# A change to a kernel

A Trainium2 kernel in Tile. Each change is traced through the code before it is run; then its result is given, and at the end why.

## The inputs

From the reference program:

~~~python
D_MODEL = 1024
BATCH = 1
SEQ = 256
DEPTH = 2
GRID_W = 64
CTX_LEN = 256
D_FF = 2816
N_MOD = 9
N_BRANCH = 3
FOURIER_GROUPS = 4
FOURIER_CH = 64
RET_HEADS = 6
RET_QK = 32
RET_V = 64
RET_CHUNK = 128
DIFF_HEADS = 6
DIFF_QK = 32
DIFF_V = 64
Q_BLOCK = 128
ROPE_BASE = 10000.0
EPS = 1e-6
F_W = FOURIER_GROUPS * FOURIER_CH
RET_QW = RET_HEADS * RET_QK
RET_VW = RET_HEADS * RET_V
DIFF_QW = DIFF_HEADS * 2 * DIFF_QK
DIFF_VW = DIFF_HEADS * DIFF_V
D_IN = F_W + 2 * RET_QW + 2 * RET_VW + 2 * DIFF_QW + DIFF_VW + N_BRANCH * D_MODEL
kernel_name = "hybrid_fourier_retention_diffattn_dit"
_drawn_inputs = setup_inputs
def setup_inputs(seed: int = 0) -> dict:
    key = jax.random.key(seed)
    ks = jax.random.split(key, 20)
    f32 = jnp.float32
    def nrm(k, shape, scale):
        return jax.random.normal(k, shape, f32) * scale
    base_logit = jnp.log(2.0 ** (5.0 + jnp.arange(RET_HEADS, dtype=f32)) - 1.0)
    return {
        "x": nrm(ks[0], (BATCH, SEQ, D_MODEL), 1.0),
        "c": nrm(ks[1], (BATCH, D_MODEL), 1.0),
        "ctx": nrm(ks[2], (BATCH, CTX_LEN, D_MODEL), 1.0),
        "c_ctx": nrm(ks[3], (D_MODEL,), 1.0),
        "w_ada": nrm(ks[4], (DEPTH, D_MODEL, N_MOD * D_MODEL), 0.5 * D_MODEL ** -0.5),
        "b_ada": nrm(ks[5], (DEPTH, N_MOD * D_MODEL), 0.02),
        "norm_g": 1.0 + nrm(ks[6], (DEPTH, 3, D_MODEL), 0.02),
        "ffn_w1": nrm(ks[7], (DEPTH, 2, D_MODEL, D_FF), D_MODEL ** -0.5),
        "ffn_w3": nrm(ks[8], (DEPTH, 2, D_MODEL, D_FF), D_MODEL ** -0.5),
        "ffn_w2": nrm(ks[9], (DEPTH, 2, D_FF, D_MODEL), D_FF ** -0.5),
        "w_in": nrm(ks[10], (DEPTH, D_MODEL, D_IN), D_MODEL ** -0.5),
        "ret_decay_logit": base_logit + nrm(ks[11], (DEPTH, 2, RET_HEADS), 0.01),
        "diff_lambda": nrm(ks[12], (DEPTH, 4, DIFF_QK), 0.1),
        "diff_subln": 1.0 + nrm(ks[13], (DEPTH, DIFF_V), 0.02),
        "w_branch_f": nrm(ks[14], (DEPTH, F_W, D_MODEL), F_W ** -0.5),
        "w_branch_r": nrm(ks[15], (DEPTH, RET_VW, D_MODEL), RET_VW ** -0.5),
        "w_branch_d": nrm(ks[16], (DEPTH, DIFF_VW, D_MODEL), DIFF_VW ** -0.5),
        "w_out": nrm(ks[17], (DEPTH, D_MODEL, D_MODEL), D_MODEL ** -0.5),
        "final_g": 1.0 + nrm(ks[18], (D_MODEL,), 0.02),
    }
def setup_inputs(seed=0):
    import zlib
    import numpy as np
    out = dict(_drawn_inputs(seed))
    spreads = {}
    factors = {'norm_g': 5.538, 'diff_subln': 26.972, 'final_g': 8.547}
    for name, (base, spread) in spreads.items():
        noise = np.random.default_rng([zlib.crc32(name.encode()), seed]).standard_normal(out[name].shape)
        drawn = base * np.exp(spread * noise) if base else spread * noise
        out[name] = jnp.asarray(drawn.astype(out[name].dtype))
    for name, factor in factors.items():
        out[name] = (out[name] * factor).astype(out[name].dtype)
    return out
~~~

## The kernel

This version passes the check below. Parts that the changes do not touch are left out, as marked.

~~~python
import math
from contextlib import ExitStack
from itertools import zip_longest
import numpy as np
import concourse.bass as bass
import concourse.tile as tile
from concourse import mybir
from concourse._compat import with_exitstack
F32 = mybir.dt.float32
F32R = mybir.dt.float32r
AF = mybir.ActivationFunctionType
ALU = mybir.AluOpType
AX = mybir.AxisListType
P = 128
D = 1024
KD = D // P
L = 256
NTOK = 2 * L
DEPTH = 2
DFF = 2816
KF = DFF // P
NMOD = 9
GRID_W = 64
HEADS = 6
QK = 32
DV = 64
EPS = 1e-6
SCALE = QK ** -0.5
O_F, O_RQ, O_RK, O_RV, O_RG, O_DQ, O_DK, O_DV, O_GT = 0, 256, 448, 640, 1024, 1408, 1792, 2176, 2560
def _constants():
# ... lines 31 to 33 left out
    def swap(half):
        m = np.zeros((P, P), f32)
        for p in range(P):
            m[p ^ half, p] = 1.0
        return m
    out["k_perm"] = np.stack([swap(16), swap(8)], 1)
    def inv(dim):
        return (10000.0 ** (-(np.arange(0, dim, 2, dtype=f32) / f32(dim)).astype(np.float64))).astype(f32)
# ... lines 42 to 56 left out
    for g in range(2):
        s = slice(64 * g, 64 * g + 64)
        cc[s, 0, s] = np.cos(ph)
        cc[s, 1, s] = np.sin(ph)
# ... lines 61 to 67 left out
def dit_kernel(ctx: ExitStack, tc: tile.TileContext, I: dict, out: bass.AP):
    nc = tc.nc
    v, s, te, gp, sy = nc.vector, nc.scalar, nc.tensor, nc.gpsimd, nc.sync
    const = ctx.enter_context(tc.tile_pool(name="const", bufs=1))
    xp = ctx.enter_context(tc.tile_pool(name="xp", bufs=1))
    hp = ctx.enter_context(tc.tile_pool(name="hp", bufs=1))
    wr = ctx.enter_context(tc.tile_pool(name="wr", bufs=4))
    wh = ctx.enter_context(tc.tile_pool(name="wh", bufs=4))
    sm = ctx.enter_context(tc.tile_pool(name="sm", bufs=2))
    ps = ctx.enter_context(tc.tile_pool(name="ps", bufs=2, space=bass.MemoryType.PSUM))
    def psum(name):
        return ps.tile([P, 2, 512], F32, tag="ps", name=name)
    def psum_bg(name):
        return ps.tile([P, 2, 512], F32, tag="psf", name=name)
    def cload(name, shape):
        t = const.tile(shape, F32, name=name)
        sy.dma_start(t, I[name])
        return t
    ident = cload("k_ident", [P, P])
    rows = sm.tile([P, L], F32, tag="h", name="rows")[0:72, 0:P]
# ... lines 88 to 91 left out
    ones = const.tile([P, P], F32, name="ones")
    v.memset(ones, 1.0 / D)
    bones = const.tile([P, P], F32, name="bones")
# ... lines 95 to 97 left out
    ones32 = const.tile([P, 32], F32, name="ones32")
    v.memset(ones32, 1.0)
    eps = const.tile([P, 1], F32, name="eps")
    v.memset(eps, EPS)
    X = [xp.tile([P, KD, NTOK], F32, tag="x", name="xT")]
    dram = ctx.enter_context(tc.tile_pool(name="dram", bufs=1, space=bass.MemoryType.DRAM))
    colT = const.tile([P, 72], F32, name="colT")
    pt = psum("pt_rows")
    te.transpose(pt[:, 0, 0:72], rows[0:72, :], ident[0:72, 0:72])
    v.tensor_copy(colT, pt[:, 0, 0:72])
    cs = const.tile([P, KD, 2], F32, name="cs")
# ... lines 109 to 112 left out
    for l in range(DEPTH):
        modT.append(const.tile([P, NMOD, KD, 2], F32, name=f"modT{l}"))
        biasT.append(const.tile([P, NMOD * KD], F32, name=f"biasT{l}"))
    amod = [const.tile([P, 3, KD, 2], F32, name=f"amod{l}") for l in range(DEPTH)]
    gmod = [const.tile([P, 3, KD, 2], F32, name=f"gmod{l}") for l in range(DEPTH)]
    def load_bias(l):
        br = sm.tile([P, L], F32, tag="h", name=f"brow{l}")[0:72, 0:P]
        sy.dma_start(br, I["b_ada"][l].rearrange("(k p) -> k p", p=P))
        pb = psum_bg(f"pb{l}")
        te.transpose(pb[:, 0, 0:72], br, ident[0:72, 0:72])
        v.tensor_copy(biasT[l], pb[:, 0, 0:72])
    def modulated(l, m):
        if m % 3 == 1:
            n = m // 3
            v.scalar_tensor_tensor(amod[l][:, n], modT[l][:, m], 1.0, ng[:, l, n].unsqueeze(2).to_broadcast([P, KD, 2]),
                                   op0=ALU.add, op1=ALU.mult)
        if m in (2, 5, 8):
            v.tensor_scalar_mul(gmod[l][:, (2, 8, 5).index(m)], modT[l][:, m], 0.5)
    def ada_first(l, hf, pool, c32):
        pa = psum_bg(f"pa{l}")
        for k in range(KD):
            w = wr.tile([P, 2, 512], F32, tag="wr", name="wada")
# ... lines 135 to 140 left out
        mrow = pool.tile([64, 512], F32, tag="mrow", name="mrow")
        v.tensor_copy(mrow, pa[0:64, 0, :])
        for b in range(4):
            te.transpose(pa[:, 1, b * 64:(b + 1) * 64], mrow[:, b * P:(b + 1) * P], ident[0:64, 0:64])
        k4 = slice(4 * hf, 4 * hf + 4)
        v.tensor_tensor(modT[l][:, 0:2, k4],
                        pa[:, 1, 0:256].rearrange("p (b m r) -> p m b r", b=4, m=2)[:, :, :, 0:2],
                        biasT[l][:, 0:16].rearrange("p (m k) -> p m k", m=2)[:, :, k4].unsqueeze(3)
                        .to_broadcast([P, 2, 4, 2]), ALU.add)
        v.scalar_tensor_tensor(amod[l][:, 0, k4], modT[l][:, 1, k4], 1.0,
                               ng[:, l, 0, k4].unsqueeze(2).to_broadcast([P, 4, 2]), op0=ALU.add, op1=ALU.mult)
        yield
    def ada(l, m, pool):
        acc = pool.tile([P, 2, D], F32, tag="aacc", name="aacc")
        for k in range(KD):
            w = wr.tile([P, D], F32, tag="wr", name="wada")
            sy.dma_start(w, I["w_ada"][l, k * P:(k + 1) * P, m * D:(m + 1) * D])
            for t in range(2):
                if k == 0:
                    v.tensor_scalar_mul(acc[:, t], w, cs[:, k, t:t + 1])
                else:
                    v.scalar_tensor_tensor(acc[:, t], w, cs[:, k, t:t + 1], acc[:, t], op0=ALU.mult, op1=ALU.add)
            yield
        pa = psum_bg(f"pa{l}_{m}")
        for q in range(4):
            te.matmul(pa[32 * q:32 * q + 32, 0, :], ones32, acc[:, q % 2, (q // 2) * 512:(q // 2 + 1) * 512],
                      start=True, stop=True, tile_position=(0, 32 * q))
        mrow = pool.tile([P, 512], F32, tag="mrow", name="mrow")
        v.tensor_copy(mrow, pa[:, 0, :])
        for b in range(4):
            te.transpose(pa[:, 1, b * P:(b + 1) * P], mrow[:, b * P:(b + 1) * P], ident)
        v.tensor_tensor(modT[l][:, m].rearrange("p (h b) t -> p h b t", h=2),
                        pa[:, 1, :].rearrange("p (b h t r) -> p h b t r", b=4, h=2, t=2)[:, :, :, :, 0],
                        biasT[l][:, 8 * m:8 * m + 8].rearrange("p (h b) -> p h b", h=2).unsqueeze(3)
                        .to_broadcast([P, 2, 4, 2]), ALU.add)
        modulated(l, m)
        yield
    pending = []
    def background(n):
        while n > 0 and pending:
            try:
                next(pending[0])
                n -= 1
            except StopIteration:
                pending.pop(0)
    def weave(main, fill, share):
        due = 0.0
        live = True
        for _ in main:
            due += share
            while live and due >= 1:
                due -= 1
                live = next(fill, "end") != "end"
        for _ in fill:
            pass
    def split(srcs, nk, n, own=None):
        pool, tag = own or (wh, "w")
        raw = wr.tile([P, nk, n], F32, tag="wr", name="wraw")
        o = 0
        for src in srcs:
            wd = src.shape[-1]
            sy.dma_start(raw[:, :, o:o + wd], src)
            o += wd
        if tag == "v":
            hi, lo = (pool.tile([P, 3, NTOK], F32R, tag=f"v{i}", name=x).rearrange("p a b -> p (a b)")[:, 0:nk * n]
                      .rearrange("p (k n) -> p k n", k=nk) for i, x in enumerate(("whi", "wlo")))
        else:
            hi = pool.tile([P, nk, n], F32R, tag=tag + "hi", name="whi")
            lo = pool.tile([P, nk, n], F32R, tag=tag + "lo", name="wlo")
        split_act(hi, lo, raw)
        return hi, lo
    def rowsof(w, k0, nk, c0, n):
        return w[k0 * P:(k0 + nk) * P, c0:c0 + n].rearrange("(k p) n -> p k n", p=P)
    def mm3(o, wt, k, c0, x, start, stop):
        hi, lo = wt
        xh, xl = x
        a, b = hi[:, k, c0:c0 + P], lo[:, k, c0:c0 + P]
        te.matmul(o, a, xh, start=start, stop=False)
        te.matmul(o, a, xl, start=False, stop=False)
        te.matmul(o, b, xh, start=False, stop=stop)
    def split_act(hi, lo, src):
        s.copy(hi, src)
        v.tensor_tensor(lo, src, hi.bitcast(F32), ALU.subtract)
    def rsqrt(y, t, ms):
        s.activation(y, ms, AF.Abs_reciprocal_sqrt, bias=eps)
        v.tensor_tensor(t, y, y, ALU.mult)
        v.scalar_tensor_tensor(t, ms, EPS, t, op0=ALU.add, op1=ALU.mult)
        v.tensor_scalar(t, t, -0.5, 1.5, op0=ALU.mult, op1=ALU.add)
        v.tensor_tensor(y, y, t, ALU.mult)
    class Stats:
        def __init__(self, name):
            self.name, self.n = name, [0, 0]
            self.acc = sm.tile([P, NTOK], F32, tag="acc", name=f"acc_{name}", bufs=1)
            self.rstd = sm.tile([P, NTOK], F32, tag="rstd", name=f"rstd_{name}", bufs=1)
        def add(self, k, t, close=True):
            c = slice(t * L, (t + 1) * L)
            if self.n[t] == 0:
                s.activation(self.acc[:, c], X[0][:, k, c], AF.Square)
            else:
                sq = sm.tile([P, L], F32, tag="sq", name="sq")
                s.activation(sq, X[0][:, k, c], AF.Square)
                v.tensor_tensor(self.acc[:, c], self.acc[:, c], sq, ALU.add)
            self.n[t] += 1
            if self.n[t] == KD and close:
                self.close(t)
        def close(self, t):
            c = slice(t * L, (t + 1) * L)
            ms = psum(f"ms_{self.name}{t}")[:, 0, 0:L]
            te.matmul(ms, ones, self.acc[:, c], start=True, stop=True)
            tmp = sm.tile([P, L], F32, tag="sq", name="rtmp")
            rsqrt(self.rstd[:, c], tmp, ms)
    def norm_mod(st, l, n, nt, hhi, hlo, ks=range(KD)):
        for t in range(nt // L):
            c = slice(t * L, (t + 1) * L)
            for k in ks:
                h = sm.tile([P, L], F32, tag="h", name="h")
                v.tensor_tensor(h, X[0][:, k, c], st.rstd[:, c], ALU.mult)
                s.activation(h, h, AF.Identity, scale=amod[l][:, n, k, t:t + 1], bias=modT[l][:, 3 * n, k, t:t + 1])
                split_act(hhi[:, k, c], hlo[:, k, c], h)
    def residual(gate, d, t, acc):
        c = slice(t * L, (t + 1) * L)
        v.scalar_tensor_tensor(X[0][:, d, c], acc[:, c], gate[:, d, t:t + 1], X[0][:, d, c],
                               op0=ALU.mult, op1=ALU.add)
    def product(acc, chunks, x, nt, apart=False, outer=False, tiles=2):
        xh, xl = x
        last = chunks[-1][1] + chunks[-1][2] - 1
        for c in ([slice(t * L, (t + 1) * L) for t in range(nt // L)] if apart else [slice(0, nt)]):
            for ms in ([(m,) for m in range(tiles)] if outer else [range(tiles)]):
                for wt, k0, n in chunks:
                    for k in range(n):
                        for m in ms:
                            mm3(acc[:, m, c], wt, k, m * P, (xh[:, k0 + k, c], xl[:, k0 + k, c]),
                                k0 + k == 0, k0 + k == last)
            yield
    def run(gen):
        for _ in gen:
            pass
    def new_h(name):
        return (hp.tile([P, KD, NTOK], F32R, tag="hhi", name=f"hhi_{name}"),
                hp.tile([P, KD, NTOK], F32R, tag="hlo", name=f"hlo_{name}"))
    def load(w, kt, c0, r0=0, pool=None, tags=()):
        return [(split([rowsof(w, r0 + k, min(4, kt - k), c0, 2 * P)], min(4, kt - k), 2 * P,
                       pool and (pool, tags[k // 4])), k, min(4, kt - k))
                for k in range(0, kt, 4)]
    def to_residual(w, kt, x, nt, gate, st, pool, tags, r0=0):
        for cg in range(4):
            acc = psum("py")
            last = st is not None and cg == 3
            if last:
                chunks = load(w, kt, cg * 2 * P, r0, pool, tags)
                for t, _ in enumerate(product(acc, chunks, x, nt, apart=True, outer=True)):
                    for d in range(2):
                        residual(gate, 2 * cg + d, t, acc[:, d])
                        st.add(2 * cg + d, t)
            else:
                for k in range(0, kt, 4):
                    n = min(4, kt - k)
                    wt = split([rowsof(w, r0 + k, n, cg * 2 * P, 2 * P)], n, 2 * P)
                    for i in range(n):
                        for m in range(2):
                            mm3(acc[:, m, 0:nt], wt, i, m * P, (x[0][:, k + i, 0:nt], x[1][:, k + i, 0:nt]),
                                k + i == 0, k + i == kt - 1)
                    yield
                for t in range(nt // L):
                    for d in range(2):
                        residual(gate, 2 * cg + d, t, acc[:, d])
                        if st is not None:
                            st.add(2 * cg + d, t)
    def ffn(l, f, nt, st, mods, rest=None):
        hhi, hlo = new_h(f"f{l}{f}")
        w1, w3, w2 = I["ffn_w1"][l, f], I["ffn_w3"][l, f], I["ffn_w2"][l, f]
        if rest is None:
            first = [load(w, KD, 0) for w in (w1, w3)]
            norm_mod(st, l, 2 * f, nt, hhi, hlo)
            st = Stats(f"f{l}{f}")
        with tc.tile_pool(name=f"ffn{l}{f}", bufs=1) as fp:
            steps = (ada(*m, fp) for m in mods)
            pending[:] = [x for x in steps]
            total = len(mods) * (KD + 1)
            state = [0, 0]
            def tick():
                state[0] += 1
                want = min(total, -(-total * state[0] // 56))
                background(want - state[1])
                state[1] = max(want, state[1])
            for half, (g0, g1) in enumerate(((0, 6), (6, 11))):
                nk = 2 * (g1 - g0)
                ghi = fp.tile([P, 12, NTOK], F32R, tag="ghi", name="ghi")
                glo = fp.tile([P, 12, NTOK], F32R, tag="glo", name="glo")
                for g in range(g0, g1):
                    p1, p3 = psum("p1"), psum_bg("p3")
                    if g == 0 and rest is not None:
                        for k0 in (0, 4):
                            wts = [split([rowsof(w, k0, 4, 0, 2 * P)], 4, 2 * P) for w in (w1, w3)]
                            for _ in zip(rest, range(KD if k0 == 0 else 1)):
                                pass
                            norm_mod(st, l, 2 * f, nt, hhi, hlo, range(k0, k0 + 4))
                            for acc, wt in zip((p1, p3), wts):
                                for k in range(4):
                                    for m in range(2):
                                        mm3(acc[:, m, 0:nt], wt, k, m * P, (hhi[:, k0 + k, 0:nt], hlo[:, k0 + k, 0:nt]),
                                            k0 + k == 0, k0 + k == KD - 1)
                        st = Stats(f"f{l}{f}")
                    elif g == 0:
                        for _ in zip_longest(*[product(acc, c, (hhi, hlo), nt, apart=True) for acc, c in zip((p1, p3), first)]):
                            pass
                    else:
                        for acc, w in ((p1, w1), (p3, w3)):
                            run(product(acc, load(w, KD, g * 2 * P), (hhi, hlo), nt))
                            tick()
                            tick()
                    j = slice(2 * (g - g0), 2 * (g - g0) + 2)
                    gt = fp.tile([P, 2, NTOK], F32, tag="gt", name="gt")[:, :, 0:nt]
                    s.activation(gt, p1[:, :, 0:nt], AF.Silu)
                    v.tensor_tensor(gt, gt, p3[:, :, 0:nt], ALU.mult)
                    split_act(ghi[:, j, 0:nt], glo[:, j, 0:nt], gt)
                for _ in to_residual(w2, nk, (ghi, glo), nt, gmod[l][:, f], st if half else None, fp, ("a", "b", "c"), 2 * g0):
                    tick()
        return st
    mixer_consts = {}
    def load_mixer_consts():
        mixer_consts.update(perm=cload("k_perm", [P, 2, P]), rope=cload("k_rope", [P, 4, L]),
                            dist=cload("k_dist", [P, 384]))
    lgs, lams, slns = [], [], []
    def mixer_scalars(l):
        z = sm.tile([P, 12], F32, tag="z", name="z", bufs=1)
        sy.dma_start(z, I["ret_decay_logit"][l].rearrange("a h -> (a h)").unsqueeze(0).to_broadcast([P, 12]))
        e = sm.tile([P, 12], F32, tag="z1", name="z1", bufs=1)
# ... lines 369 to 371 left out
        r = sm.tile([P, 12], F32, tag="z2", name="z2", bufs=1)
        v.tensor_scalar_add(r, e, 2.0)
        v.reciprocal(r, r)
        v.tensor_tensor(r, r, e, ALU.mult)
        r2 = sm.tile([P, 12], F32, tag="z3", name="z3", bufs=1)
        v.tensor_tensor(r2, r, r, ALU.mult)
        q = sm.tile([P, 12], F32, tag="z4", name="z4", bufs=1)
        v.memset(q, 1.0 / 17)
        for i in range(7, -1, -1):
            v.tensor_tensor(q, q, r2, ALU.mult)
            v.tensor_scalar_add(q, q, 1.0 / (2 * i + 1))
        v.tensor_tensor(q, q, r, ALU.mult)
        lg = const.tile([P, 4, 12], F32, name=f"lg{l}")
        v.tensor_scalar_min(z, z, 0.0)
        v.scalar_tensor_tensor(lg[:, 0], q, -2.0, z, op0=ALU.mult, op1=ALU.add)
        v.tensor_scalar_mul(lg[:, 1], lg[:, 0], -1.0)
        v.tensor_scalar_mul(lg[:, 2], lg[:, 0], float(L))
        lgs.append(lg)
        lv = sm.tile([P, 4, QK], F32, tag="lv", name="lv", bufs=1)
        sy.dma_start(lv, I["diff_lambda"][l].rearrange("a d -> (a d)").unsqueeze(0).to_broadcast([P, 4 * QK]))
        pr = sm.tile([P, 2, QK], F32, tag="lvp", name="lvp", bufs=1)
        v.tensor_tensor(pr, lv[:, 0:4:2], lv[:, 1:4:2], ALU.mult)
        ls = sm.tile([P, 2], F32, tag="lvs", name="lvs", bufs=1)
        v.reduce_sum(ls, pr, axis=AX.X)
        s.activation(ls, ls, AF.Exp)
        lam_init = 0.8 - 0.6 * math.exp(-0.3 * l)
        nlam = const.tile([P, 1], F32, name=f"nlam{l}")
# ... lines 399 to 401 left out
        sl = const.tile([P, 1], F32, name=f"subln{l}")
# ... lines 403 to 406 left out
    def mixer(l, nq, st):
        nt = NTOK
        nqt = nq // P
        lg, nlam, sln = lgs[l], lams[l], slns[l]
        perm, rope, dist = (mixer_consts[k] for k in ("perm", "rope", "dist"))
        hhi, hlo = new_h(f"m{l}")
        win = I["w_in"][l]
        def hx(k, n):
            return hhi[:, k, 0:n], hlo[:, k, 0:n]
        later = []
        def drain():
            while later:
                later.pop(0)()
        def proj(segs, n, evac, get=psum, apart=False):
            width = sum(wd for sg in segs for _, wd in sg)
            acc = get("pj")
# ... lines 423 to 429 left out
            def weights(c):
                return split([rowsof(win, 4 * c, 4, c0, wd) for c0, wd in runs], 4, width)
            if apart:
                chunks = [(weights(c), 4 * c, 4) for c in range(2)]
                yield
                for _ in product(acc, chunks, (hhi, hlo), n, apart=True, tiles=len(segs)):
                    yield
            else:
                for c in range(2):
                    wt = weights(c)
                    for k in range(4):
                        kk = 4 * c + k
                        for j in range(len(segs)):
                            mm3(acc[:, j, 0:n], wt, k, j * P, hx(kk, n), kk == 0, kk == KD - 1)
                    drain()
                    if c == 0:
# ... lines 446 to 449 left out
        with tc.tile_pool(name=f"mx{l}", bufs=1) as mp:
            br = [mp.tile([P, n, nq], F32, name=f"br{i}_{l}") for i, n in enumerate((2, 3, 3))]
            mixed = [None, mp.tile([P, 4, nq], F32, name=f"mixB{l}")]
            ml = ExitStack()
            mq = ml.enter_context(tc.tile_pool(name=f"mq{l}", bufs=1))
            mt = ml.enter_context(tc.tile_pool(name=f"mt{l}", bufs=2))
            def roped(dst, a, n, which, parts):
                rt = mt.tile([P, 2, L], F32, tag="rt", name="rt")
                raw, t1 = rt[:, 0], rt[:, 1]
                s.copy(raw, a[:, 0:L])
                if n > L:
                    for t, (p0, p1) in zip(dst, parts):
                        s.copy(t[0:p1 - p0, L:n], a[p0:p1, L:n])
                def rotate():
                    pp = psum_bg("pp")
                    te.matmul(pp[:, 0, 0:L], perm[:, which], raw, start=True, stop=True)
                    v.tensor_tensor(t1, raw, rope[:, 2 * which], ALU.mult)
                    v.tensor_tensor(raw, pp[:, 0, 0:L], rope[:, 2 * which + 1], ALU.mult)
                    for t, (p0, p1) in zip(dst, parts):
                        v.tensor_tensor(t[0:p1 - p0, 0:L], t1[p0:p1], raw[p0:p1], ALU.add)
                later.append(rotate)
            rqt = mq.tile([P, 2, NTOK], F32, tag="aT0", name="rq")
            rkt = mq.tile([P, 2, NTOK], F32, tag="aT1", name="rk")
            rq, rk = [rqt[:, 0], rqt[:, 1]], [rkt[:, 0], rkt[:, 1]]
            def rev(j, a):
                if j == 0:
                    roped([rq[0]], a, nq, 0, [(0, P)])
                else:
                    roped([rk[0]], a, nt, 0, [(0, P)])
            first = [proj([[(O_RQ, P)], [(O_RK, P)]], nt, rev, apart=True),
                     proj([[(O_RQ + P, 64), (O_RK + P, 64)]], nt,
                          lambda j, a: roped([rq[1], rk[1]], a, nt, 0, [(0, 64), (64, P)]), apart=True)]
            for p in first:
                next(p)
            norm_mod(st, l, 1, nt, hhi, hlo)
            st = Stats(f"m{l}")
            shared = nq > L
            if shared:
                kept = dram.tile([P, KD, NTOK], F32, name="kept")
                sy.dma_start(kept, X[0])
            for _ in zip_longest(*first):
                pass
            stacks = {}
            def stack_places():
                if shared:
                    both = xp.tile([P, KD, NTOK], F32R, tag="x", name="qk")
                    return both[:, 0:4], both[:, 4:8]
                return (mq.tile([P, 4, nq], F32R, tag="qs", name="qs", bufs=2),
                        mq.tile([P, 4, NTOK], F32R, tag="ks", name="ks", bufs=2))
            def stack(q, k, qs, ks, heads, tags):
                ENG = (v.tensor_copy, s.copy)
                n = 0
                for src, dst, lows in ((k, ks, (0, 0, 1)), (q, qs, (0, 1, 0))):
                    w, rows = dst.shape[-1], slice(0, 32 * heads)
                    part = [(mt if tags[i] == "rt" else mq).tile([P, NTOK], F32R, tag=tags[i], name=f"part{i}")[rows, 0:w]
                            for i in range(2)]
                    split_act(part[0], part[1], src[rows, 0:w])
# ... lines 507 to 513 left out
            def stacked(j, tags=("rt", "rt")):
                stacks[j] = stack_places()
                yield from stack(dq[j], dk[j], *stacks[j], 4, tags)
            def proj_tok(c0, dst):
                accs = [psum("pv"), psum_bg("pv")]
                for c in range(KD // 2):
                    hi, lo = split([rowsof(win, c * 2, 2, c0, 384)], 2, 384)
                    for j in range(4):
                        o = accs[j // 2][:, j % 2, 0:384]
                        ts = slice(j * P, (j + 1) * P)
                        for k in range(2):
                            kk = 2 * c + k
                            te.matmul(o, hhi[:, kk, ts], hi[:, k], start=(kk == 0), stop=False)
                            te.matmul(o, hhi[:, kk, ts], lo[:, k], start=False, stop=False)
                            te.matmul(o, hlo[:, kk, ts], hi[:, k], start=False, stop=(kk == KD - 1))
                    if c == 1:
                        drain()
                for j in range(4):
                    s.copy(dst[:, j], accs[j // 2][:, j % 2, 0:384])
            rv = mq.tile([P, 4, HEADS * DV], F32, tag="v0", name="rv")
            proj_tok(O_RV, rv)
            rstacks = [stack_places()]
            if shared:
                both = mp.tile([P, 4, nq], F32R, tag="mixA", name="qk2")
# ... lines 538 to 540 left out
            for i in range(2):
                run(stack(rq[i], rk[i], *rstacks[i], (4, 2)[i], ("g0", "g1")))
            dv = mq.tile([P, 4, HEADS * DV], F32, name="dv")
            proj_tok(O_DV, dv)
            dq = [mq.tile([P, nq], F32, name=f"dq{j}") for j in range(3)]
            dk = [mq.tile([P, NTOK], F32, name=f"dk{j}") for j in range(3)]
            uT, rg = br[2][:, 0:2], mixed[1][:, 0:3]
            def silu2(j, a):
                s.activation(rg[:, j], a, AF.Tanh, scale=0.5)
                v.scalar_tensor_tensor(rg[:, j], rg[:, j], 1.0, a, op0=ALU.add, op1=ALU.mult)
            def projections():
                yield from proj([[(O_DK, P)], [(O_DK + P, P)]], nt,
                                lambda j, a: roped([dk[j]], a, nt, 1, [(0, P)]), psum_bg)
                yield from proj([[(O_F, P)], [(O_F + P, P)]], nq,
                                lambda j, a: s.copy(uT[:, j, 0:nq], a), psum_bg)
                yield from proj([[(O_RG, P)], [(O_RG + P, P)]], nq,
                                silu2, psum_bg)
                yield from proj([[(O_DQ, P)], [(O_DQ + P, P)]], nq,
                                lambda j, a: roped([dq[j]], a, nq, 1, [(0, P)]), psum_bg)
                drain()
                yield from stacked(0, ("g0", "g1"))
                yield from proj([[(O_RG + 2 * P, P)]], nq,
                                lambda j, a: silu2(2, a), psum_bg)
                yield from proj([[(O_DK + 2 * P, P)]], nt,
                                lambda j, a: roped([dk[2]], a, nt, 1, [(0, P)]), psum_bg)
                yield from proj([[(O_DQ + 2 * P, P)]], nq,
                                lambda j, a: roped([dq[2]], a, nq, 1, [(0, P)]), psum_bg)
                drain()
            def fourier():
                dftc = wr.tile([P, 2, P], F32, tag="wr", name="dftc")
                sy.dma_start(dftc, I["k_dftc"])
                dftl = wr.tile([P, 2, 2, L], F32, tag="wr", name="dftl")
                sy.dma_start(dftl, I["k_dftl"])
                fa = mixed[0].rearrange("p k n -> p (k n)").rearrange("p (t a b c) -> p t a b c", t=nqt, a=2, b=2)
                for tt in range(nqt):
                    pf = psum("pf")
                    for ct in range(2):
                        te.matmul(pf[:, 0, ct * 256:(ct + 1) * 256], uT[:, ct, tt * P:(tt + 1) * P],
                                  dftc.rearrange("p a b -> p (a b)"), start=True, stop=True)
                    s.copy(fa[:, tt].rearrange("p a b c -> p (a b c)"), pf[:, 0])
                for t in range(nq // L):
                    pf = psum("pf2")
                    for ct in range(2):
                        for lt in range(2):
# ... lines 585 to 588 left out
            def readout(n, finish):
                for j in range(3):
                    o = br[n][:, j, 0:nq]
                    tmp = mt.tile([P, 2, NTOK], F32, tag="big", name="osq")
                    y, t = tmp[:, 0, 0:nq], tmp[:, 1, 0:nq]
                    s.activation(y, o, AF.Square)
                    ms = psum("po")[:, 0, 0:nq]
                    te.matmul(ms, bones, y, start=True, stop=True)
                    rsqrt(y, t, ms)
                    finish(j, o, y)
            def retention():
                for j in range(HEADS // 2):
                    masks = []
                    mask = mq.tile([P, 4, 384], F32, tag="v1", name="mask")
                    for h in (2 * j, 2 * j + 1):
                        lf, lb = slice(h, h + 1), slice(6 + h, 7 + h)
                        m1, m2 = mask[:, 2 * (h % 2)], mask[:, 2 * (h % 2) + 1]
                        m3 = mt.tile([P, NTOK], F32, tag="rt", name="m3")[:, 0:384]
                        v.tensor_scalar(m1, dist, 0.0, lg[:, 0, lf], op0=ALU.max, op1=ALU.mult)
                        v.tensor_scalar(m2, dist, 0.0, lg[:, 1, lb], op0=ALU.min, op1=ALU.mult)
                        v.tensor_tensor(m1, m1, m2, ALU.add)
                        s.activation(m1, m1, AF.Exp)
                        v.tensor_tensor(m1[:, P:2 * P], m1[:, P:2 * P], ident, ALU.add)
                        s.activation(m2, dist, AF.Exp, scale=lg[:, 0, lf], bias=lg[:, 2, lf])
                        s.activation(m3, dist, AF.Exp, scale=lg[:, 1, lb], bias=lg[:, 2, lb])
                        v.tensor_tensor(m2, m2, m3, ALU.add)
                        masks.append((m1, m2))
                    for t in range(nq // L):
                        keys = (0, 1, 2, 3) if t == 0 else (2, 3)
                        sds = []
                        for i in range(2):
                            h = 2 * j + i
                            hq, hk = rstacks[h // 4]
                            pS = psum("pS")
                            sd = mt.tile([P, 4, L], F32, tag="big", name="sd")
                            for n, jt in enumerate(keys):
                                te.matmul(pS[:, n // 2, (n % 2) * L:(n % 2 + 1) * L], hk[0:96, h % 4, jt * P:(jt + 1) * P],
                                          hq[0:96, h % 4, t * L:(t + 1) * L], start=True, stop=True)
                            for n, jt in enumerate(keys):
                                o = pS[:, n // 2, (n % 2) * L:(n % 2 + 1) * L]
                                w0 = P - P * (jt % 2)
                                mk = masks[i][0 if jt // 2 == t else 1]
                                v.scalar_tensor_tensor(sd[:, n], o, SCALE, mk[:, w0:w0 + L], op0=ALU.mult, op1=ALU.mult)
                            sds.append(sd)
                            yield
                        pO = psum("pO")
                        for n, jt in enumerate(keys):
                            for i in range(2):
# ... lines 637 to 641 left out
            def retention_out(j, o, y):
                v.tensor_tensor(y, y, rg[:, j, 0:nq], ALU.mult)
                v.scalar_tensor_tensor(o, o, 0.5, y, op0=ALU.mult, op1=ALU.mult)
            weave(retention(), projections(), 0.8 if nq > L else 1.5)
            mixed[0] = mp.tile([P, 4, nq], F32, tag="mixA", name="mixA")
            fourier()
            readout(1, retention_out)
            def attention():
                late = None
                for j in range(HEADS // 2):
                    if late is not None:
# ... lines 653 to 655 left out
                        late = None
                    if shared and j > 0:
                        yield from stacked(j)
                    qs, ks = stacks[j]
                    if not shared and j < 2:
                        yield from stacked(j + 1)
                    for t in range(nq // L):
                        k0, nk = (0, 4) if t == 0 else (2, 2)
                        aT = [mq.tile([P, 4, L], F32, tag=f"aT{i}", name=f"aT{i}") for i in range(2)]
                        for it in range(2):
                            for i in range(2):
                                ts = slice(t * L + it * P, t * L + (it + 1) * P)
                                pS = psum("pD")
                                nm = mt.tile([P, 2], F32, tag="nm", name="nm")
                                sums = mt.tile([P, 2], F32, tag="sums", name="sums")
                                ex = mt.tile([P, 2, 512], F32, tag="big", name="ex")
                                for m in range(2):
                                    te.matmul(pS[:, m, 0:nk * P], qs[0:96, 2 * i + m, ts],
                                              ks[0:96, 2 * i + m, k0 * P:(k0 + nk) * P], start=True, stop=True)
                                v.reduce_max(nm, pS[:, :, 0:nk * P], axis=AX.X)
                                v.tensor_scalar_mul(nm, nm, -SCALE)
# ... lines 677 to 679 left out
                                v.reciprocal(sums, sums)
                                v.tensor_tensor(sums[:, 1:2], sums[:, 1:2], nlam, ALU.mult)
                                v.tensor_scalar_mul(ex[:, 0, 0:nk * P], ex[:, 0, 0:nk * P], sums[:, 0:1])
                                v.scalar_tensor_tensor(ex[:, 1, 0:nk * P], ex[:, 1, 0:nk * P], sums[:, 1:2],
                                                       ex[:, 0, 0:nk * P], op0=ALU.mult, op1=ALU.add)
                                def values(j=j, t=t, it=it, i=i, k0=k0, nk=nk, ex=ex, aT=aT):
                                    pT = psum("pT")
                                    for kt in range(nk):
                                        te.transpose(pT[:, 0, kt * P:(kt + 1) * P], ex[:, 1, kt * P:(kt + 1) * P], ident)
# ... lines 689 to 692 left out
                                    def pv():
                                        for kt in range(nk):
                                            for i in range(2):
                                                h = 2 * j + i
                                                te.matmul(pT[DV * i:DV * (i + 1), 1, 0:L],
                                                          dv[:, k0 + kt, h * DV:(h + 1) * DV], aT[i][:, kt],
                                                          start=(kt == 0), stop=(kt == nk - 1),
                                                          tile_position=(0, DV * i))
                                        v.tensor_copy(br[2][:, j, t * L:(t + 1) * L], pT[:, 1, 0:L])
# ... lines 702 to 713 left out
            def attention_out(j, o, y):
                v.scalar_tensor_tensor(o, o, sln, y, op0=ALU.mult, op1=ALU.mult)
            wb = [(I["w_branch_f"][l], 2), (I["w_branch_r"][l], 3), (I["w_branch_d"][l], 3)]
            def merged(n, get, pool):
                w, nk = wb[n]
                bh = pool.tile([P, 3, NTOK], F32R, tag="v0", name="bh")[:, 0:nk, 0:nq]
                bl = pool.tile([P, 3, NTOK], F32R, tag="v1", name="bl")[:, 0:nk, 0:nq]
                split_act(bh, bl, br[n][:, :, 0:nq])
                late = None
                for d in range(0, KD, 2):
                    acc = get("pg")
                    for c in range(2):
                        wt = split([rowsof(win, 4 * c, 4, O_GT + n * D + d * P, 256)], 4, 256)
                        for k in range(4):
                            kk = 4 * c + k
                            for m in range(2):
                                mm3(acc[:, m, 0:nq], wt, k, m * P, hx(kk, nq), kk == 0, kk == KD - 1)
                            if k == 1:
                                yield
# ... lines 733 to 735 left out
                    gts = [pool.tile([P, NTOK], F32, tag=f"g{m}", name="gt")[:, 0:nq] for m in range(2)]
                    for m in range(2):
                        s.activation(gts[m], acc[:, m, 0:nq], AF.Tanh, scale=0.5)
                    wt = split([rowsof(w, 0, nk, d * P, 256)], nk, 256)
                    def branch(d=d, gts=gts, wt=wt):
                        acc = get("pb")
                        for m in range(2):
                            for k in range(nk):
                                mm3(acc[:, m, 0:nq], wt, k, m * P, (bh[:, k], bl[:, k]), k == 0, k == nk - 1)
                        for m in range(2):
                            o, gt = mixed[d // 4][:, d % 4 + m], gts[m]
                            to = o if n == 0 else gt
                            v.scalar_tensor_tensor(to, gt, 1.0, acc[:, m, 0:nq], op0=ALU.add, op1=ALU.mult)
                            if n > 0:
                                v.tensor_tensor(o, o, gt, ALU.add)
# ... lines 751 to 753 left out
            def fills():
                yield from merged(0, psum_bg, mq)
                yield from merged(1, psum_bg, mq)
# ... lines 757 to 759 left out
            if shared:
                X[0] = xp.tile([P, KD, NTOK], F32, tag="x", name="xT")
                sy.dma_start(X[0], kept)
            with tc.tile_pool(name=f"mm{l}", bufs=1) as mm:
                run(merged(2, psum_bg, mm))
                mhi = mm.tile([P, KD, NTOK], F32R, name="mhi")
                mlo = mm.tile([P, KD, NTOK], F32R, name="mlo")
# ... lines 767 to 771 left out
    st = Stats("x")
    with tc.tile_pool(name="xin", bufs=1) as xi:
        c32 = xi.tile([P, KD, 32], F32, name="c32")
        v.memset(c32, 0.0)
        v.tensor_copy(c32[:, :, 0:2], cs)
        with tc.tile_pool(name="xl", bufs=1) as xl:
            xr = [xl.tile([P, D], F32, name=f"xr{t}") for t in range(4)]
# ... lines 779 to 796 left out
        st = ffn(0, 0, NTOK, st, [(0, m) for m in range(2, 8)], ada_first(0, 1, xi, c32))
# ... lines 798 to 800 left out
    st = mixer(0, NTOK, st)
    load_bias(1)
    st = ffn(0, 1, NTOK, st, [(0, 8)] + [(1, m) for m in range(4)])
    st = ffn(1, 0, NTOK, st, [(1, m) for m in range(4, 9)])
    st = mixer(1, L, st)
    st = ffn(1, 1, L, st, [])
    with tc.tile_pool(name="outp", bufs=2) as op:
        xg = op.tile([P, KD, L], F32, name="xg")
        for k in range(KD):
            v.scalar_tensor_tensor(xg[:, k], X[0][:, k, 0:L], fg[:, k:k + 1], st.rstd[:, 0:L], op0=ALU.mult, op1=ALU.mult)
        for t in range(2):
# ... lines 812 to 814 left out
            ot = op.tile([P, D], F32, tag="ot", name="ot")
            s.copy(ot, pt.rearrange("p a b -> p (a b)"))
            sy.dma_start(out[0, t * P:(t + 1) * P, :], ot)
_INS = ["x", "c", "ctx", "c_ctx", "w_ada", "b_ada", "norm_g", "ffn_w1", "ffn_w3", "ffn_w2", "w_in",
        "ret_decay_logit", "diff_lambda", "diff_subln", "w_branch_f", "w_branch_r", "w_branch_d", "w_out", "final_g"]
def kernel(**inputs):
# ... lines 821 to 827 left out
    for name, a in arrays.items():
        args[name] = nc.dram_tensor(name, a.shape, mybir.dt.from_np(a.dtype), kind="ExternalInput").ap()
    o = nc.dram_tensor("out", (1, L, D), F32, kind="ExternalOutput").ap()
# ... lines 831 to 835 left out
~~~

## The check

Each version is built for the chip and then run in the instruction-level simulator with its race detector on. The run must end, and the outputs must be finite and agree with the reference within bounds. A version can fail by a data race, a semaphore race, a deadlock, NaN or inf, wrong values, a read of memory that it has not written, or a refusal by the build. The simulator fills memory that was never written with NaN and refuses most reads of bytes that still belong to an earlier tile. Tile gives a tile its slot at its first write; tiles of one tag take their slots in the order in which the code first writes them, while other ready work may be reordered; a deadlock over slots is found when the kernel is built. The race detector takes semaphore waits and drains, with what follows from them, as order. Queue order serves between TensorE's matmuls and transposes, except in the row-tile case below; on another engine it does not order a compute instruction's write after an earlier compute instruction's read, whatever the distance. It also counts as data races, when nothing orders them, two engines on one PSUM bank and 32-partition quadrant, reads included; two matmuls from different row tiles of one tiling mode into one bank and quadrant; and two Pool instructions in which different Q7 cores both read or both write the same 16 partitions, the cores being counted from each operand's start partition. A wait on an engine's compute instruction covers its earlier compute instructions. Most reads of SBUF or PSUM bytes last written under another tensor's name are refused, padding included.

## Change 1, to the kernel above

~~~diff
--- before.py
+++ after.py
@@ -223,10 +223,9 @@
         v.tensor_tensor(lo, src, hi.bitcast(F32), ALU.subtract)
     def rsqrt(y, t, ms):
         s.activation(y, ms, AF.Abs_reciprocal_sqrt, bias=eps)
-        v.tensor_tensor(t, y, y, ALU.mult)
-        v.scalar_tensor_tensor(t, ms, EPS, t, op0=ALU.add, op1=ALU.mult)
-        v.tensor_scalar(t, t, -0.5, 1.5, op0=ALU.mult, op1=ALU.add)
-        v.tensor_tensor(y, y, t, ALU.mult)
+        v.scalar_tensor_tensor(t, ms, EPS, y, op0=ALU.add, op1=ALU.mult)
+        v.scalar_tensor_tensor(t, t, -0.5, y, op0=ALU.mult, op1=ALU.mult)
+        v.scalar_tensor_tensor(y, t, 1.5, y, op0=ALU.add, op1=ALU.mult)
     class Stats:
         def __init__(self, name):
             self.name, self.n = name, [0, 0]
@@ -245,22 +244,40 @@
                 self.close(t)
         def close(self, t):
             c = slice(t * L, (t + 1) * L)
-            ms = psum(f"ms_{self.name}{t}")[:, 0, 0:L]
+            ms = psum_bg(f"ms_{self.name}{t}")[:, 0, 0:L]
             te.matmul(ms, ones, self.acc[:, c], start=True, stop=True)
             tmp = sm.tile([P, L], F32, tag="sq", name="rtmp")
             rsqrt(self.rstd[:, c], tmp, ms)
-    def norm_mod(st, l, n, nt, hhi, hlo, ks=range(KD)):
-        for t in range(nt // L):
+    def norm_mod(st, l, n, ts, hhi, hlo, ks=range(KD)):
+        for t in ts:
             c = slice(t * L, (t + 1) * L)
             for k in ks:
                 h = sm.tile([P, L], F32, tag="h", name="h")
                 v.tensor_tensor(h, X[0][:, k, c], st.rstd[:, c], ALU.mult)
                 s.activation(h, h, AF.Identity, scale=amod[l][:, n, k, t:t + 1], bias=modT[l][:, 3 * n, k, t:t + 1])
                 split_act(hhi[:, k, c], hlo[:, k, c], h)
+    def enter(st, l, n, nt, hhi, hlo, products):
+        for t in range(nt // L):
+            if t > 0:
+                st.close(t)
+            norm_mod(st, l, n, (t,), hhi, hlo)
+            for p in products:
+                next(p)
+        for p in products:
+            run(p)
     def residual(gate, d, t, acc):
         c = slice(t * L, (t + 1) * L)
         v.scalar_tensor_tensor(X[0][:, d, c], acc[:, c], gate[:, d, t:t + 1], X[0][:, d, c],
                                op0=ALU.mult, op1=ALU.add)
+    def products(accs, chunks, x, nt):
+        for c in [slice(t * L, (t + 1) * L) for t in range(nt // L)]:
+            for parts in zip(*chunks):
+                for k in range(parts[0][2]):
+                    for acc, (wt, k0, n) in zip(accs, parts):
+                        for m in range(2):
+                            mm3(acc[:, m, c], wt, k, m * P, (x[0][:, k0 + k, c], x[1][:, k0 + k, c]),
+                                k0 + k == 0, k0 + k == KD - 1)
+            yield
     def product(acc, chunks, x, nt, apart=False, outer=False, tiles=2):
         xh, xl = x
         last = chunks[-1][1] + chunks[-1][2] - 1
@@ -291,7 +308,7 @@
                 for t, _ in enumerate(product(acc, chunks, x, nt, apart=True, outer=True)):
                     for d in range(2):
                         residual(gate, 2 * cg + d, t, acc[:, d])
-                        st.add(2 * cg + d, t)
+                        st.add(2 * cg + d, t, close=(t == 0))
             else:
                 for k in range(0, kt, 4):
                     n = min(4, kt - k)
@@ -311,8 +328,6 @@
         w1, w3, w2 = I["ffn_w1"][l, f], I["ffn_w3"][l, f], I["ffn_w2"][l, f]
         if rest is None:
             first = [load(w, KD, 0) for w in (w1, w3)]
-            norm_mod(st, l, 2 * f, nt, hhi, hlo)
-            st = Stats(f"f{l}{f}")
         with tc.tile_pool(name=f"ffn{l}{f}", bufs=1) as fp:
             steps = (ada(*m, fp) for m in mods)
             pending[:] = [x for x in steps]
@@ -334,7 +349,7 @@
                             wts = [split([rowsof(w, k0, 4, 0, 2 * P)], 4, 2 * P) for w in (w1, w3)]
                             for _ in zip(rest, range(KD if k0 == 0 else 1)):
                                 pass
-                            norm_mod(st, l, 2 * f, nt, hhi, hlo, range(k0, k0 + 4))
+                            norm_mod(st, l, 2 * f, range(2), hhi, hlo, range(k0, k0 + 4))
                             for acc, wt in zip((p1, p3), wts):
                                 for k in range(4):
                                     for m in range(2):
@@ -342,8 +357,8 @@
                                             k0 + k == 0, k0 + k == KD - 1)
                         st = Stats(f"f{l}{f}")
                     elif g == 0:
-                        for _ in zip_longest(*[product(acc, c, (hhi, hlo), nt, apart=True) for acc, c in zip((p1, p3), first)]):
-                            pass
+                        enter(st, l, 2 * f, nt, hhi, hlo, [products((p1, p3), first, (hhi, hlo), nt)])
+                        st = Stats(f"f{l}{f}")
                     else:
                         for acc, w in ((p1, w1), (p3, w3)):
                             run(product(acc, load(w, KD, g * 2 * P), (hhi, hlo), nt))
@@ -481,14 +496,12 @@
                           lambda j, a: roped([rq[1], rk[1]], a, nt, 0, [(0, 64), (64, P)]), apart=True)]
             for p in first:
                 next(p)
-            norm_mod(st, l, 1, nt, hhi, hlo)
+            shared = nq > L
+            enter(st, l, 1, nt, hhi, hlo, first)
             st = Stats(f"m{l}")
-            shared = nq > L
             if shared:
                 kept = dram.tile([P, KD, NTOK], F32, name="kept")
                 sy.dma_start(kept, X[0])
-            for _ in zip_longest(*first):
-                pass
             stacks = {}
             def stack_places():
                 if shared:
~~~

### Trace

1. Hunks in order.
- `rsqrt`: four VectorE ops become three `scalar_tensor_tensor`; operands `y`, `t` (SBUF), `ms` (PSUM).
- `Stats.close`: `ms` moves from tag "ps" to tag "psf", 2 slots of 2 banks each.
- `norm_mod`: takes a list `ts` of token halves.
- New `enter`: closes t=1 late, interleaves `norm_mod` with product generators.
- New `products`: matmul order c, chunk, k, acc, m into `p1` ("ps") and `p3` ("psf").
- `to_residual`: `close=(t == 0)`.
- `ffn`: early `norm_mod` and `Stats` removed; `range(2)` in the `rest` path; `enter` and a new `Stats` at g == 0.
- `mixer`: `enter` replaces `norm_mod` and `zip_longest`; tags "acc", "rstd", "sq", "h".

2. `rsqrt` arithmetic. Old: y·(1.5 − 0.5·(ms+EPS)·y²). New: t = (ms+EPS)·y; t = (t·−0.5)·y; y = (t+1.5)·y. The same Newton step. Each op has at most one PSUM input (`ms`, first op), and all operands start at partition 0. ScalarE and VectorE both read the `ms` bank, but the VectorE op also reads `y`, which that activation writes, so it waits on it.

3. `products`, accumulation flags. `load(w, KD, 0)` gives [(wt,0,4),(wt,4,4)] per weight; `zip(*chunks)` pairs the w1 and w3 chunk. For c = 0:256: k0+k = 0 starts banks m=0 and m=1 of `p1` and `p3`, k0+k = 7 stops. `acc[:, m]` is 512 fp32, one 2 KiB bank. For c = 256:512 `start` comes again. The Trainium skill, PSUM — Partial Sum Buffer, states that a first matmul clears the written-bits of the bank and not the data. Columns 0:256 are complete by then, so they survive. The four weight pairs fill `wh` bufs=4 exactly, as `first` did before.

4. `enter` shadows `products` with its parameter; the caller evaluates `products(...)` in `ffn`, where the name is the function. After the last `next`, `run(p)` exhausts the generator. In `proj` that tail holds the `evac` calls, in lines left out (446 to 449).

5. Who writes `rstd[:, 256:512]`? In `to_residual`, counts reach KD only in the `last` branch (cg == 3, 2·3+1 → eighth add). t=0 closes there, t=1 does not. The receivers: `mixer(0)` nt=512, `ffn(0,1)`, `ffn(1,0)`, `mixer(1)` all call `enter`, whose `if t > 0: st.close(t)` comes before `norm_mod(…, (1,), …)`. `mixer(1, L)` has nq=256, so `ffn(1,1)` with nt=L needs only t=0, and the output reads `st.rstd[:, 0:L]`. The `rest` path uses `Stats("x")`, filled in lines left out (779 to 796) and untouched by the diff. No unwritten half is read.

6. Tags "acc" and "rstd", bufs=1. The new `Stats` is first written in `to_residual` of half 1, after `enter` in code. The old `acc` is last read by the matmul in `close(1)`, the old `rstd` by `norm_mod` t=1. Release precedes the next first write.

7. Slots of "psf" at `close(0)` inside `to_residual`. `py` now sits in "ps" and `ms` in "psf". Earlier `p3` tiles are consumed by `v.tensor_tensor(gt, gt, p3…)`. `pa` of `ada` is made, written and read between two yields. With `tick`, the `last` branch has no yield. Both slots are releasable; `ms` gets one.

8. Slots in `ffn` at g == 0 with `enter`, nt=512. First writes in "psf": previous `ms_0` (released after `rsqrt`), `p3` at t=0, `ms_1`. `p3` holds one slot until the Silu product, `ms_1` takes the other, freed by `ms_0` or an earlier tile. Two live, two slots. "ps" holds `p1` alone. `close(1)` reads `acc` only, so it does not depend on `p3`.

9. Slots in `mixer`. `first` uses `get=psum`: two `pj` tiles take both "ps" slots at t=0 and keep them until `evac`. With `ms` in "ps", `close(1)` would need a third slot that only `norm_mod` t=1 can free; the line `ms = psum_bg(...)` removes that cycle. In "psf", `pp` of `rotate` is deferred through `later` and written after `enter`. `ms_1` finds a free slot.

10. `proj` with `apart=True` under `enter`. `next(p)` before `enter` runs to the first `yield` after `chunks`. t=0: `norm_mod` writes `hhi[:, 0:8, 0:256]`, then each `next` emits the c = 0:256 matmuls. t=1: `close(1)`, `norm_mod` writes 256:512, each `next` emits c = 256:512. Every read of `hhi`, `hlo` follows its write in code. TensorE order in code: t=0 products, `ms_1` matmul, t=1 products. The `ms_1` matmul needs `acc[:, 256:512]`, produced before the mixer began. `norm_mod` t=1 writes `hhi` after matmuls that read the other half; even a whole-tile write-after-read wait points backward, so no cycle forms. The weights of two `proj` calls, two chunks each, use 4 "whi" and 4 "wlo" slots, unchanged.

11. `kept`. `sy.dma_start(kept, X[0])` now follows the first projections in code. `X[0]` is only read there, and `stack_places` takes tag "x" later, after the release that depends on this DMA. The order of `evac` before `Stats(...)` touches no common tile.

12. Tags "sq" and "h", bufs=2. `rtmp` of the late `close(1)` is written and read inside `rsqrt`. In `ffn`, `norm_mod` now runs inside pool `fp`; no `tick` occurs at g == 0, so `ada` work does not interleave. `brow1` ("h") from `load_bias(1)` is read by its transpose before `ffn(0,1)` and released; its `pb1` in "psf" is copied at once. No tile is added or enlarged, so no space sum is needed.

13. Bank conflicts. `ms_1` is a live tile distinct from `p1`, `p3` and both `pj`, hence on other banks. Within `py`, `residual` for t=0 reads banks that the t=1 matmuls write, under Tile's same-bank serialisation, with `close(0)` between them in code; it depends on the `st.add` chain only. All new matmuls use the full 128 rows, so no row tiles differ. Removed blocks carried no manual waits.

14. Weighing. The arithmetic is equal, every `rstd` half is written before its read, and flags are per bank and sequential. The riskiest new access is the late `st.close(1)` matmul needing a PSUM slot while two `pj` tiles hold "ps"; `ms = psum_bg(f"ms_{self.name}{t}")` closes it, and step 8 shows "psf" holds at most `p3` and `ms_1`. The mixer's closing call to `to_residual` lies in lines left out (767 to 771). The version is expected to build, run to the end and agree with the reference.

Verdict before the run: it passes the check (chance of passing: 85 in 100).

### Result

The version passed the check.

## Why change 1 passed

A near version deadlocked:

~~~text
DeadlockException: Deadlock detected!
Tile whi_3308 (needed by I-3310, InstTensorCopy from kernel.py::222) is waiting for a slot of tag 'whi' (without tag= or offset=, a tile's tag is its name) of pool 'wh' (bufs=4); all of that tag's slots are held by whi_3032, whi_3039, whi_3047, whi_3054.
Tile wraw_3503 (needed by I-3504, InstDMACopy from kernel.py::202) is waiting for a slot of tag 'wr' of pool 'wr' (bufs=4); all of that tag's slots are held by wraw_3306, wraw_3336, wraw_3382, wraw_3412.
Tile ms_f001_3170 (needed by I-3171, InstMatmult from kernel.py::248) is waiting for a slot of tag 'ps' of pool 'ps' (bufs=2); all of that tag's slots are held by pj_3028, pj_3043.
[cut]
~~~

From that version to this one:

~~~diff
--- before.py
+++ after.py
@@ -245,5 +245,5 @@
         def close(self, t):
             c = slice(t * L, (t + 1) * L)
-            ms = psum(f"ms_{self.name}{t}")[:, 0, 0:L]
+            ms = psum_bg(f"ms_{self.name}{t}")[:, 0, 0:L]
             te.matmul(ms, ones, self.acc[:, c], start=True, stop=True)
             tmp = sm.tile([P, L], F32, tag="sq", name="rtmp")
~~~

The risk sat in `enter` as the mixer calls it. Both `proj` calls in `first` use `get=psum`, so their two `pj` accumulators take both slots of tag "ps" (bufs=2) at the t=0 matmuls. They keep them through the t=1 matmuls. Those read the second half of `hhi`, which `norm_mod` writes from `st.rstd`, which the late `st.close(t)` produces through `ms`. The rule comes from the code and the message: a tile needs a free slot of its tag at first write, and a slot frees only when its holder is finished.

In the near version `ms` came from `psum`: `ms_f001_3170` waits for tag "ps", held by `pj_3028` and `pj_3043`, which wait on that `ms`. The "whi" wait likely follows, because the four weight chunks of those `proj` calls stay held until the t=1 matmuls; "wr" likely backs up behind it. The build found this cycle, so no program resulted.

The original kernel also had `ms = psum(...)`, but closed both halves in `to_residual`, before any `pj` was written. Now `ms = psum_bg(f"ms_{self.name}{t}")` takes a "psf" slot. In the mixer `pp` is deferred through `later`; in `ffn` only `p3` holds one of the two. A run on the chip: not run.

The trace in hindsight. The forecast was right. Step 9 decided it: it named the two `pj` tiles holding "ps" and the `psum_bg` line that removes the cycle, which the near version's message confirms. Step 4 rested on the left-out tail of `proj`, step 5 on the left-out filling of `Stats("x")`, and steps 5 and 14 on the mixer's left-out call to `to_residual`. The pass settles these for the simulator: `rstd` was written before its reads and the "psf" slots sufficed.

To carry over. When a statistics matmul is moved between two halves of an open accumulation, count the live tiles of its PSUM tag at that point against `bufs`, at every call site. If the holders wait on its result, it needs a tag with a free slot.
